# A change to a kernel

A Trainium2 kernel in Tile for eight cores. Each change is traced through the code before it is run; then its result is given, and at the end why.

## The reference

~~~python
import jax, jax.numpy as jnp
from jax import lax
import numpy as np
D_MODEL = 2048
BATCH = 1
SEQ = 256
DEPTH = 1
HEAD_DIM = 128
N_HEADS_MOBA = D_MODEL // (2 * HEAD_DIM)
N_HEADS_FOX = D_MODEL // (2 * HEAD_DIM)
MOBA_WIDTH = N_HEADS_MOBA * HEAD_DIM
FOX_WIDTH = N_HEADS_FOX * HEAD_DIM
MOBA_BLOCK = 256
MOBA_TOPK = 3
MOBA_Q_CHUNK = 64
FOX_Q_BLOCK = 128
D_FF = 4 * D_MODEL
RMS_EPS = 1e-6
IN_WIDTHS = (MOBA_WIDTH, MOBA_WIDTH, MOBA_WIDTH,
             FOX_WIDTH, FOX_WIDTH, FOX_WIDTH,
             N_HEADS_FOX,
             D_MODEL, D_MODEL)
D_IN = sum(IN_WIDTHS)
kernel_name = "moba_fox_gated_hybrid_layer"
def rms_norm(x, g):
    xf = x.astype(jnp.float32)
    y = xf * lax.rsqrt(jnp.mean(xf * xf, axis=-1, keepdims=True) + RMS_EPS)
    return (y * g.astype(jnp.float32)).astype(x.dtype)
def split_heads(t, n_heads):
    b, s, _ = t.shape
    return t.reshape(b, s, n_heads, HEAD_DIM).transpose(0, 2, 1, 3)
def merge_heads(t):
    b, h, s, d = t.shape
    return t.transpose(0, 2, 1, 3).reshape(b, s, h * d)
def to_chunks(a, c):
    a = a.reshape(a.shape[:2] + (a.shape[2] // c, c) + a.shape[3:])
    return jnp.moveaxis(a, 2, 0)
def from_chunks(a):
    a = jnp.moveaxis(a, 0, 2)
    return a.reshape(a.shape[:2] + (a.shape[2] * a.shape[3],) + a.shape[4:])
def alibi_slopes(n_heads):
    return jnp.exp2(-8.0 * jnp.arange(1, n_heads + 1, dtype=jnp.float32) / n_heads)
def moba_attention(q, k, v):
    b, h, s, d = q.shape
    s_pad = -(-s // MOBA_BLOCK) * MOBA_BLOCK
    pad = ((0, 0), (0, 0), (0, s_pad - s), (0, 0))
    q, k, v = jnp.pad(q, pad), jnp.pad(k, pad), jnp.pad(v, pad)
    nb = s_pad // MOBA_BLOCK
    n_sel = min(MOBA_TOPK, nb)
    scale = HEAD_DIM ** -0.5
    slopes = alibi_slopes(h)[None, :, None]
    kb = k.reshape(b, h, nb, MOBA_BLOCK, d)
    vb = v.reshape(b, h, nb, MOBA_BLOCK, d)
    kmean = jnp.mean(kb.astype(jnp.float32), axis=3)
    gate = jnp.einsum('bhtd,bhnd->bhtn', q.astype(jnp.float32), kmean)
    q_blk = jnp.arange(s_pad) // MOBA_BLOCK
    past = jnp.arange(nb)[None, :] < q_blk[:, None]
    gate = jnp.where(past, gate, -jnp.inf)
    top_vals, sel = lax.top_k(gate, n_sel)
    valid = jnp.isfinite(top_vals)
    bi = jnp.arange(b)[:, None, None, None]
    hi = jnp.arange(h)[None, :, None, None]
    blk_off = jnp.arange(MOBA_BLOCK)
    def chunk(args):
        ci, qc, selc, validc = args
        q_pos = ci * MOBA_Q_CHUNK + jnp.arange(MOBA_Q_CHUNK)
        own = (ci * MOBA_Q_CHUNK) // MOBA_BLOCK
        k_own = lax.dynamic_index_in_dim(kb, own, axis=2, keepdims=False)
        v_own = lax.dynamic_index_in_dim(vb, own, axis=2, keepdims=False)
        dist_own = (q_pos[:, None] - (own * MOBA_BLOCK + blk_off)[None, :])
        s_own = jnp.einsum('bhcd,bhsd->bhcs', qc, k_own).astype(jnp.float32) * scale
        s_own = s_own - slopes[..., None] * jnp.abs(dist_own).astype(jnp.float32)
        s_own = jnp.where(dist_own >= 0, s_own, -jnp.inf)
        k_sel = kb[bi, hi, selc]
        v_sel = vb[bi, hi, selc]
        s_sel = jnp.einsum('bhcd,bhcjsd->bhcjs', qc, k_sel).astype(jnp.float32) * scale
        sel_pos = selc[..., None] * MOBA_BLOCK + blk_off
        dist_sel = jnp.abs(q_pos[None, None, :, None, None] - sel_pos).astype(jnp.float32)
        s_sel = s_sel - slopes[..., None, None] * dist_sel
        s_sel = jnp.where(validc[..., None], s_sel, -jnp.inf)
        c, j = selc.shape[2], selc.shape[3]
        scores = jnp.concatenate([s_sel.reshape(b, h, c, j * MOBA_BLOCK), s_own], axis=-1)
        p = jax.nn.softmax(scores, axis=-1).astype(v.dtype)
        p_sel = p[..., :j * MOBA_BLOCK].reshape(b, h, c, j, MOBA_BLOCK)
        p_own = p[..., j * MOBA_BLOCK:]
        return (jnp.einsum('bhcjs,bhcjsd->bhcd', p_sel, v_sel)
                + jnp.einsum('bhcs,bhsd->bhcd', p_own, v_own))
    nc = s_pad // MOBA_Q_CHUNK
    out = lax.map(chunk, (jnp.arange(nc), to_chunks(q, MOBA_Q_CHUNK),
                          to_chunks(sel, MOBA_Q_CHUNK), to_chunks(valid, MOBA_Q_CHUNK)))
    return from_chunks(out)[:, :, :s]
def forgetting_attention(q, k, v, f_logit, b_forget):
    b, h, s, d = q.shape
    scale = HEAD_DIM ** -0.5
    log_f = jax.nn.log_sigmoid(f_logit.astype(jnp.float32) + b_forget.astype(jnp.float32))
    c = jnp.cumsum(log_f, axis=1).transpose(0, 2, 1)
    key_pos = jnp.arange(s)
    def chunk(args):
        ci, qc, cq = args
        sc = jnp.einsum('bhcd,bhsd->bhcs', qc, k).astype(jnp.float32) * scale
        sc = sc + cq[..., None] - c[:, :, None, :]
        q_pos = ci * FOX_Q_BLOCK + jnp.arange(FOX_Q_BLOCK)
        sc = jnp.where(q_pos[:, None] >= key_pos[None, :], sc, -jnp.inf)
        p = jax.nn.softmax(sc, axis=-1).astype(v.dtype)
        return jnp.einsum('bhcs,bhsd->bhcd', p, v)
    nc = s // FOX_Q_BLOCK
    cq = c.reshape(b, h, nc, FOX_Q_BLOCK).transpose(2, 0, 1, 3)
    out = lax.map(chunk, (jnp.arange(nc), to_chunks(q, FOX_Q_BLOCK), cq))
    return from_chunks(out)
def setup_float32(seed: int = 0) -> dict:
    key = jax.random.key(0)
    ks = jax.random.split(key, 11)
    f32 = jnp.float32
    def normal(k, shape, scale):
        return jax.random.normal(k, shape, f32) * scale
    return {
        "x": normal(ks[0], (BATCH, SEQ, D_MODEL), 1.0),
        "norm_mix_g": 1.0 + normal(ks[1], (D_MODEL,), 0.02),
        "w_in": normal(ks[2], (D_MODEL, D_IN), D_MODEL ** -0.5),
        "b_forget": 2.0 + normal(ks[3], (N_HEADS_FOX,), 0.5),
        "w_proj_a": normal(ks[4], (MOBA_WIDTH, D_MODEL), MOBA_WIDTH ** -0.5),
        "w_proj_b": normal(ks[5], (FOX_WIDTH, D_MODEL), FOX_WIDTH ** -0.5),
        "w_out": normal(ks[6], (D_MODEL, D_MODEL), D_MODEL ** -0.5),
        "norm_mlp_g": 1.0 + normal(ks[7], (D_MODEL,), 0.02),
        "w_up": normal(ks[8], (D_MODEL, D_FF), D_MODEL ** -0.5),
        "w_down": normal(ks[9], (D_FF, D_MODEL), D_FF ** -0.5),
        "norm_final_g": 1.0 + normal(ks[10], (D_MODEL,), 0.02),
    }
def reference_float32(x, norm_mix_g, w_in, b_forget, w_proj_a, w_proj_b, w_out,
              norm_mlp_g, w_up, w_down, norm_final_g):
    split_idx = list(np.cumsum(IN_WIDTHS)[:-1])
    for _ in range(DEPTH):
        hn = rms_norm(x, norm_mix_g)
        z = hn @ w_in
        q_a, k_a, v_a, q_b, k_b, v_b, f_logit, g_a, g_b = jnp.split(z, split_idx, axis=-1)
        a = moba_attention(split_heads(q_a, N_HEADS_MOBA), split_heads(k_a, N_HEADS_MOBA),
                           split_heads(v_a, N_HEADS_MOBA))
        bfx = forgetting_attention(split_heads(q_b, N_HEADS_FOX), split_heads(k_b, N_HEADS_FOX),
                                   split_heads(v_b, N_HEADS_FOX), f_logit, b_forget)
        a = merge_heads(a) @ w_proj_a
        bfx = merge_heads(bfx) @ w_proj_b
        merged = jax.nn.sigmoid(g_a) * a + jax.nn.sigmoid(g_b) * bfx
        x = x + merged @ w_out
        hm = rms_norm(x, norm_mlp_g)
        x = x + jnp.square(jax.nn.relu(hm @ w_up)) @ w_down
    return rms_norm(x, norm_final_g)
_drawn_inputs = setup_float32
def setup_float32(seed=0):
    import zlib
    import numpy as np
    out = dict(_drawn_inputs(seed))
    spreads = {}
    factors = {'norm_mix_g': 5.752, 'norm_mlp_g': 3.209, 'norm_final_g': 2.87}
    for name, (base, spread) in spreads.items():
        noise = np.random.default_rng([zlib.crc32(name.encode()), seed]).standard_normal(out[name].shape)
        drawn = base * np.exp(spread * noise) if base else spread * noise
        out[name] = __import__('jax').numpy.asarray(drawn.astype(out[name].dtype))
    for name, factor in factors.items():
        out[name] = (out[name] * factor).astype(out[name].dtype)
    return out
def setup_inputs():
    return {k: jnp.asarray(v).astype(jnp.bfloat16) for k, v in setup_float32(0).items()}
def reference(**inputs):
    out = reference_float32(**{k: v.astype(jnp.float32) for k, v in inputs.items()})
    return jax.tree.map(lambda v: v.astype(jnp.bfloat16), out)
~~~

## The kernel

This version passes the check below. Parts that the changes do not touch are left out, as marked.

~~~python
import numpy as np
import ml_dtypes
from concourse import mybir, bass
BF = mybir.dt.bfloat16
F32 = mybir.dt.float32
ALU = mybir.AluOpType
ACT = mybir.ActivationFunctionType
AX = mybir.AxisListType
D = 2048
KT = 16
EPS = 1e-6
SCALE = 128.0 ** -0.5
NEG = -1e30
ALL = ("core_a", "core_b", "hbm")
def input_shard_spec():
    return {
        "w_proj_a": (None, ALL),
        "w_proj_b": (None, ALL),
        "w_out": (None, ALL),
        "norm_mlp_g": (ALL,),
        "w_up": (None, ALL),
        "w_down": (ALL, None),
    }
def _consts():
    bf = ml_dtypes.bfloat16
    p = np.arange(128)
    ident = np.eye(128, dtype=np.float32)
    tri = (p[:, None] <= p[None, :]).astype(np.float32)
    mask = np.where(p[None, :] <= p[:, None], 0.0, NEG).astype(np.float32)
# ... lines 30 to 37 stand in the diff
        if c < 4:
            par[c, 0] = 2.0 ** -(2 * c + 1)
            par[c, 1] = 2.0 ** -(2 * c + 2)
        else:
            par[c, 2] = -1.0
            par[c, 3] = -1.0
    return early, late, par
def kernel(tc, ins, outs):
    nc = tc.nc
    x = ins["x"]
    w_in = ins["w_in"]
    out = outs[0]
    early_np, late_np, par_np = _consts()
    early_d = nc.inline_tensor(early_np, name="c_early")
    late_d = nc.inline_tensor(late_np, name="c_late")
    par_d = nc.inline_tensor(par_np, name="c_par")
    V, S, T = nc.vector, nc.scalar, nc.tensor
    with (
        tc.sbuf_pool(name="w", bufs=1) as wp,
        tc.sbuf_pool(name="act", bufs=1) as ap,
        tc.sbuf_pool(name="tmp", bufs=2) as tp,
        tc.psum_pool(name="ps", bufs=8) as pp,
        tc.manual_schedule(engines={mybir.EngineType.PE, mybir.EngineType.DVE, mybir.EngineType.Activation, mybir.EngineType.SP}),
    ):
        def bank(name):
            return pp.tile([128, 512], F32, name=name, tag="ps")
        queued = []
        held = {}
        def wait_for(inst, name, why):
            tc.add_manual_dep(inst, name, mybir.DependencyInfo(mybir.DependencyClass.Sync, mybir.DependencyReason.DATA), reason=why)
        def mark(name, i):
            for inst in held.get(name, ()):
# ... lines 70 to 91 stand in the diff
        wpb = wp.tile([128, 8, 256], BF, name="wpb")
        wo = wp.tile([128, KT, 256], BF, name="wo")
# ... lines 94 to 101 stand in the diff
        xv = x[0, :, :].rearrange("(h p) d -> p h d", p=128)
        def load_x(c):
            load(x_sb[:, :, c * 512:(c + 1) * 512], xv[:, :, c * 512:(c + 1) * 512])
        def load_w(c, js):
            ks = slice(4 * c, 4 * c + 4)
            for j in js:
                load(wq[:, ks, j * 256:(j + 1) * 256], w3[:, ks, bass.ds(qoff + j * 1024, 256)])
        load_x(0)
        load(early[:, 0:128], early_d[:, 0:128])
        load(gst[0:16, :], ins["norm_mix_g"][:].rearrange("(k p) -> k p", p=128))
# ... lines 112 to 128 stand in the diff
        for j in range(2):
            for c in range(4):
                ks = slice(c * 4, c * 4 + 4)
                load(wg[:, ks, j, :], w3[:, ks, bass.ds(pid_sp * 256 + 6152 + j * 2048, 256)])
        for wt, nm in ((wpa, "w_proj_a"), (wpb, "w_proj_b")):
# ... lines 134 to 140 stand in the diff
            load(wo[:, ks, :], ins["w_out"][:, :].rearrange("(k p) n -> p k n", p=128)[:, ks, :],
                 after={0: "o_src0", 2: "o_src1"}.get(c))
        wu3 = ins["w_up"][:, :].rearrange("(k p) n -> p k n", p=128)
        for c in range(16):
            ks, fs = slice(c % 8 * 2, c % 8 * 2 + 2), slice(c // 8 * 512, c // 8 * 512 + 512)
            load(wu[:, ks, fs], wu3[:, ks, fs], after={1: "m_src0", 5: "x2_src0", 8: "x2_src1"}.get(c))
        load(late[:], late_d[:, :])
        load(g3[:], ins["norm_final_g"][:].rearrange("(j c) -> j c", c=256).unsqueeze(0).broadcast_to([16, 8, 256]))
        wd3 = ins["w_down"][:, :].rearrange("(k p) n -> p k n", p=128)
        wdA = wp.tile([128, 6, D], BF, name="wdA", tag="wA")
        wdB = wp.tile([128, 2, D], BF, name="wdB", tag="wB")
        wd = [wdA[:, f, :] for f in range(6)] + [wdB[:, f, :] for f in range(2)]
        for n in range(4):
            ns = slice(n * 512, n * 512 + 512)
            for c in range(0, 6, 2):
                load(wdA[:, c:c + 2, ns], wd3[:, c:c + 2, ns])
            load(wdB[:, :, ns], wd3[:, 6:8, ns])
        groups = [list(range(8))]
        o_src = [ap.tile([128, 256], BF, name=f"o_src{h}") for h in range(2)]
        o_all = [ap.tile([128, 8, 256], BF, name=f"o_all{h}") for h in range(2)]
        m_src = [ap.tile([128, 256], BF, name=f"m_src{h}") for h in range(2)]
        m_all = ap.tile([128, 8, 256], BF, name="m_all")
        m_half = [ap.tile([128, 8, 128], BF, name=f"m_half{t}") for t in range(2)]
        x2_src = [ap.tile([128, 256], BF, name=f"x2_src{h}") for h in range(2)]
        x2_all = [ap.tile([128, 8, 256], BF, name=f"x2_all{h}") for h in range(2)]
        xr_src = [ap.tile([128, 256], BF, name=f"xr_src{h}") for h in range(2)]
        xr_own = [ap.tile([128, 256], BF, name=f"xr_own{h}") for h in range(2)]
        rs_src0 = ap.tile([128, D], BF, name="rsh_src")
        rs_own0 = ap.tile([128, 8, 256], BF, name="rsh_own")
        rs_src = [ap.tile([128, 512], BF, name=f"rs_src{n}") for n in range(4)]
# ... lines 171 to 179 stand in the diff
                s = cc.sems[sem_i[0]]
                sem_i[0] += 1
                inc = cc.remote_dma_broadcast_einops(dst, src, remote_sem=s, repeat="R p f -> S p R f")
                cc.wait_inc(s, inc, acquire=[dst])
            def a2a(dst, src, pattern="R (S t) f -> S (R t) f"):
                s = cc.sems[sem_i[0]]
                sem_i[0] += 1
                inc = cc.remote_dma_broadcast_einops(dst, src, remote_sem=s, rearrange=pattern)
                cc.wait_inc(s, inc, acquire=[dst])
            warm = ap.tile([128, 256], BF, name="warm")
            V.memset(warm[:], 1.0)
            epsb = ap.tile([128, 1], F32, name="epsb")
            V.memset(epsb[:], EPS)
            wps = bank("wps")
            for _ in range(10):
                T.matmul(wps[:, 0:256], lhsT=warm[:, 0:128], rhs=warm[:], start=True, stop=True)
            gT = ap.tile([128, 16], F32, name="gT")
            def gain_cols():
                gps = bank("gps")
# ... lines 199 to 207 stand in the diff
                for k in range(2):
                    for h in range(2):
                        T.transpose(tpsb[:, k, h * 128:(h + 1) * 128], x_sb[:, h, (kk0 + k) * 128:(kk0 + k + 1) * 128], ident)
                if kk0 == 0:
                    gain_cols()
                for k in range(2):
                    kk = kk0 + k
                    if kk0 % 4 == 0:
                        V.tensor_scalar_mul(xT[:, kk, :], tpsb[:, k, :], gT[:, kk:kk + 1])
                    else:
                        S.activation(xT[:, kk, :], tpsb[:, k, :], ACT.Copy, scale=gT[:, kk:kk + 1])
            def x_squares(c):
                for h in range(2):
                    sq = tp.tile([128, 512], BF, name="sq")
                    S.activation(sq[:], x_sb[:, h, c * 512:(c + 1) * 512], ACT.Square, accum_out=ss[:, h, c:c + 1])
            def x_chunk(c):
                x_tiles(4 * c)
                x_tiles(4 * c + 2)
                x_squares(c)
            def q_mm(kk, j):
# ... lines 228 to 238 stand in the diff
                    for kk in range(4 * c, 4 * c + 4):
                        q_mm(kk, j)
# ... lines 241 to 264 stand in the diff
            rqh = ap.tile([128, 2], BF, name="rqh")
            rql = ap.tile([128, 2], BF, name="rql")
# ... lines 267 to 272 stand in the diff
                for rx in (rqh, rql):
                    T.matmul(r_ps[:, h * 128:(h + 1) * 128], lhsT=rx[:, h:h + 1].broadcast_to([128, 128]), rhs=ident,
                             start=rx is rqh, stop=rx is rql)
            q_chunk(3)
            tg = [[ap.tile([128, 256], F32, name=f"tg{h}{j}") for j in range(2)] for h in range(2)]
            g_ps = {}
            def gate_steps():
                for j, h in ((0, 0), (1, 0), (0, 1), (1, 1)):
                    ps = bank("g_ps")
                    g_ps[j, h] = ps
# ... lines 283 to 289 stand in the diff
                for _ in range(n):
                    next(steps, None)
            def gate_out(j, h):
                V.tensor_tensor(tg[h][j][:].rearrange("p (a b) -> p a b", b=128), g_ps[j, h][:, 0:256].rearrange("p (a b) -> p a b", b=128),
                                rbc[:, h * 128:(h + 1) * 128].unsqueeze(1).broadcast_to([128, 2, 128]), ALU.mult)
                S.activation(tg[h][j][:], tg[h][j][:], ACT.Tanh, scale=0.5 / SCALE ** 0.5)
            z = ap.tile([128, 2, 2], F32, name="z")
            vt = ap.tile([128, 2, 256], BF, name="vt")
            for h in range(2):
                V.scalar_tensor_tensor(z[:, h, :], v_ps[h][:, 256:258], rstd[:, h:h + 1], bfg[:], ALU.mult, ALU.add)
            rbc = ap.tile([128, 256], F32, name="rbc")
            V.tensor_copy(rbc[:], r_ps[:, 0:256])
            za = ap.tile([128, 2, 2], F32, name="za")
            S.activation(za[:], z[:], ACT.Abs)
            S.activation(za[:], za[:], ACT.Exp, scale=-1.0)
            S.activation(za[:], za[:], ACT.Ln, bias=1.0)
            qT = ap.tile([128, 2, 2, 128], F32, name="qT")
            kT = ap.tile([128, 2, 2, 128], F32, name="kT")
            q4 = q_ps[:].rearrange("p (t h n) -> p t h n", t=2, h=2)
            k4 = k_ps[:].rearrange("p (t h n) -> p t h n", t=2, h=2)
            def evac(dst, src, h):
                V.tensor_tensor(dst[:, :, h, :], src[:, :, h, :],
                                rbc[:, h * 128:(h + 1) * 128].unsqueeze(1).broadcast_to([128, 2, 128]), ALU.mult)
            evac(qT, q4, 0)
            evac(qT, q4, 1)
            lf = ap.tile([128, 2, 2], F32, name="lf")
            lt = ap.tile([128, 2, 2], F32, name="lt")
            lfh = ap.tile([128, 2, 2], BF, name="lfh")
            lfl = ap.tile([128, 2, 2], BF, name="lfl")
            slope = par[:, 0:2].unsqueeze(1).broadcast_to([128, 2, 2])
            V.scalar_tensor_tensor(lt[:], z[:], 0.0, za[:], ALU.min, ALU.subtract)
            V.scalar_tensor_tensor(lf[:], lt[:], par[:, 2:3], slope, ALU.mult, ALU.add)
            V.scalar_tensor_tensor(lfh[:], lt[:], par[:, 2:3], slope, ALU.mult, ALU.add)
            V.tensor_tensor(lfl[:], lf[:], lfh[:], ALU.subtract)
            for h in range(2):
                S.activation(vt[:, h, :], v_ps[h][:, 0:256], ACT.Copy, scale=rstd[:, h:h + 1])
            evac(kT, k4, 0)
            evac(kT, k4, 1)
            s_ps = [bank("s_ps0"), bank("s_ps1")]
            s3 = [s_ps[0][:, 0:256].rearrange("p (h j) -> p h j", h=2), s_ps[1][:].rearrange("p (h j) -> p h j", h=2)]
            pr = [ap.tile([128, 2, 256], BF, name=f"pr{h}") for h in range(2)]
# ... lines 331 to 358 stand in the diff
                V.reciprocal(sm[:], sm[:])
                for hd in range(2):
                    V.tensor_scalar(pr[h][:, hd, 0:n], pr[h][:, hd, 0:n], sm[:, hd:hd + 1], 0.5, ALU.mult, ALU.mult)
            t_ps = {}
            def transp(h):
                t_ps[h] = bank("t_ps")
                tb = t_ps[h][:].bitcast(BF).rearrange("p (h j q) -> p h j q", h=2, q=128)
                for hd in range(2):
                    for j in range(h + 1):
                        T.transpose(tb[:, hd, j, :], pr[h][:, hd, j * 128:(j + 1) * 128], ident)
                if h == 0:
                    S.activation(pT[h][:, :, 0:1, :], tb[:, :, 0:1, :], ACT.Copy)
                else:
                    V.tensor_copy(pT[h][:], tb[:, :, 0:2, :])
            def pv(h):
                o_ps = bank("o_ps")
                for hd in range(2):
                    for j in range(h + 1):
                        T.matmul(o_ps[:, hd * 128:(hd + 1) * 128], lhsT=vt[:, j, hd * 128:(hd + 1) * 128], rhs=pT[h][:, hd, j, :],
                                 start=j == 0, stop=j == h)
                mark(f"o_src{h}", V.tensor_copy(o_src[h][:], o_ps[:, 0:256]))
                gather(o_all[h][:], o_src[h][:])
            def proj(h):
                p_ps = [[bank(f"p_ps{ab}{t}") for t in range(2)] for ab in range(2)]
                o4 = o_all[h][:].rearrange("p r (a b) -> p (r a) b", b=128)
                tt = [tp.tile([128, 256], F32, name=f"tt{ab}") for ab in range(2)]
                for t in range(2):
                    cs = slice(t * 128, (t + 1) * 128)
                    for ab in range(2):
                        wsb = wpa if ab == 0 else wpb
                        ps = p_ps[ab][t][:, 0:128]
                        for kk in range(8):
                            T.matmul(ps, lhsT=wsb[:, kk, cs], rhs=o4[:, ab * 8 + kk, :], start=kk == 0, stop=kk == 7)
                        V.scalar_tensor_tensor(tt[ab][:, cs], tg[h][ab][:, cs], 1.0, ps, ALU.add, ALU.mult)
                    last = V.tensor_tensor(m_src[h][:, cs], tt[0][:, cs], tt[1][:, cs], ALU.add)
                    if h == 1:
                        gather(m_half[t][:], m_src[h][:, cs])
# ... lines 396 to 407 stand in the diff
            pv(0)
            normalize(1, sm1)
            fill(20)
            transp(1)
# ... lines 412 to 431 stand in the diff
                w_ps = [bank("w_ps0"), bank("w_ps1")]
                for t in range(2):
                    wps = w_ps[t][:, 0:128]
                    T.matmul(wps, lhsT=x_own[:, h, t * 128:(t + 1) * 128], rhs=ident, start=True, stop=False)
                    for i in range(KT):
                        a, r = i // 8, i % 8
                        T.matmul(wps, lhsT=wo[:, 2 * r + a, t * 128:(t + 1) * 128],
                                 rhs=m4[:, r, a, :] if h == 0 else m_half[a][:, r, :], start=False, stop=i == KT - 1)
                    if t == 0:
                        S.activation(x2_src[h][:, 0:128], wps, ACT.Copy, scale=gT2[:, 0:1])
                    else:
                        mark(f"x2_src{h}", V.tensor_scalar_mul(x2_src[h][:, 128:256], wps, gT2[:, 1:2]))
                gather(x2_all[h][:], x2_src[h][:])
                S.activation(x2r[h][:, 0, :], w_ps[0][:, 0:128], ACT.Copy)
                V.tensor_copy(x2r[h][:, 1, :], w_ps[1][:, 0:128])
            def own_rows(h):
                xt_ps = bank("xt_ps")
                xtb = xt_ps[:].bitcast(BF)
                for t in range(2):
                    T.transpose(xtb[:, t * 128:(t + 1) * 128], x2r[h][:, t, :], ident)
                V.tensor_copy(xr_src[h][:], xtb[:, 0:256])
                a2a(xr_own[h][:], xr_src[h][:], "R (S t) f -> S (t R) f")
            own_rows(0)
            u = [ap.tile([128, 8, 128], BF, name=f"u{h}") for h in range(2)]
            for f2, h in ((0, 0), (0, 1), (1, 0), (1, 1)):
                x4 = x2_all[h][:].rearrange("p r (a b) -> p (r a) b", b=128)
                h_ps = bank("h_ps")
                order = [(f, kk) for f in range(4) for kk in range(KT)]
                if h == 0:
                    order.sort(key=lambda i: i[1])
                for i, (f, kk) in enumerate(order):
                    ff = f2 * 4 + f
                    T.matmul(h_ps[:, f * 128:(f + 1) * 128], lhsT=wu[:, kk, ff * 128:(ff + 1) * 128], rhs=x4[:, kk, :],
                             start=i == 0 if h == 0 else kk == 0, stop=kk == KT - 1, skip_group_check=h == 0)
                hr = tp.tile([128, 512], BF, name="hr")
                S.activation(hr[:], h_ps[:], ACT.Relu)
                V.tensor_tensor(u[h][:, f2 * 4:f2 * 4 + 4, :].rearrange("p a b -> p (a b)"), hr[:], hr[:], ALU.mult)
                if f2 == 0 and h == 0:
                    own_rows(1)
            grpf = ap.tile([128, 128], F32, name="grpf")
            V.tensor_copy(grpf[:], late[:, 136:264])
            xq = [ap.tile([128, 256], (F32, BF)[h], name=f"xq{h}") for h in range(2)]
            eq = [ap.tile([128, 1], F32, name=f"eq{h}") for h in range(2)]
            y_ps = bank("y_ps")
            def own_stats(h):
                sq = tp.tile([128, 256], BF, name="sq3")
                sr = tp.tile([128, 1], F32, name="sr")
                S.activation(sq[:], xr_own[h][:], ACT.Square, accum_out=sr[:])
                return sr
            def own_scale(h, sr):
                rr_ps = bank("rr_ps")
                T.matmul(rr_ps[:, 0:1], lhsT=grpf[:], rhs=sr[:], start=True, stop=True)
                q = tp.tile([128, 1], F32, name="q")
                V.tensor_scalar(q[:], rr_ps[:, 0:1], 1.0 / D, EPS, ALU.mult, ALU.add)
                V.tensor_scalar(eq[h][:], q[:], q[:], EPS, ALU.mult, ALU.mult)
                V.tensor_scalar_mul(xq[h][:], xr_own[h][:], q[:])
            shared_sem, shared_inc = [], []
            def down(h, n, mid=None):
                if h == 1 and n == 3:
                    for lo, w in ((0, 256), (256, 128), (384, 128)):
                        d_ps = bank("d_ps")
                        o = n * 512 + lo
                        for ff in range(8):
                            T.matmul(d_ps[:, 0:w], lhsT=u[h][:, ff, :], rhs=wd[ff][:, o:o + w], start=ff == 0, stop=ff == 7)
                        cs = slice(lo, lo + w)
                        if lo < 384:
                            S.activation(rs_src[n][:, cs], d_ps[:, 0:w], ACT.Copy)
                        else:
                            mark("rs_last", V.tensor_copy(rs_src[n][:, cs], d_ps[:, 0:w]))
                        if lo != 256:
                            cs = slice(256 if lo else 0, 512 if lo else 256)
                            a2a(rs_own[n][:, cs], rs_src[n][:, cs])
                    return
                d_ps = bank("d_ps")
                for ff in range(8):
                    T.matmul(d_ps[:], lhsT=u[h][:, ff, :], rhs=wd[ff][:, n * 512:(n + 1) * 512], start=ff == 0, stop=ff == 7)
                    if mid and ff == 5:
                        mid()
                dst = rs_src[n][:] if h else rs_src0[:, n * 512:(n + 1) * 512]
                if n % 2:
                    S.activation(dst, d_ps[:], ACT.Copy)
                else:
                    V.tensor_copy(dst, d_ps[:])
                if h == 1:
                    if n in (0, 2):
                        shared_inc.clear()
                        shared_sem.clear()
                        shared_sem.append(cc.sems[sem_i[0]])
                        sem_i[0] += 1
                    shared_inc.append(cc.remote_dma_broadcast_einops(rs_own[n][:], rs_src[n][:], remote_sem=shared_sem[0],
                                                                     rearrange="R (S t) f -> S (R t) f"))
                    if n > 0:
                        cc.wait_inc(shared_sem[0], sum(shared_inc), acquire=[rs_own[i][:] for i in ((0, 1) if n == 1 else (2,))])
                elif n == 3:
                    a2a(rs_own0[:], rs_src0[:].rearrange("p (j f) -> p j f", j=8), "R (S t) j f -> S (t j) R f")
            def reduce_rows(n):
                for i in range(2):
                    j = n * 2 + i
                    T.matmul(y_ps[:, 0:256], lhsT=late[:, 7 - j:135 - j], rhs=rs_own[n][:, i * 256:(i + 1) * 256],
                             start=False, stop=j == 7)
            def sum_rows():
# ... lines 533 to 535 left out
                V.tensor_tensor(a4[:], rs_own0[:, 0:4, :], rs_own0[:, 4:8, :], ALU.add)
                V.tensor_tensor(a2[:], a4[:, 0:2, :], a4[:, 2:4, :], ALU.add)
                V.tensor_tensor(y0[:], a2[:, 0, :], xq[0][:], ALU.add)
                V.tensor_tensor(y0[:], y0[:], a2[:, 1, :], ALU.add)
                return y0[:]
            def final_a(y):
                sq = tp.tile([128, 256], BF, name="sq4")
                ss_ = tp.tile([128, 1], F32, name="ss4")
                S.activation(sq[:], y, ACT.Square, accum_out=ss_[:])
                xg = tp.tile([128, 256], BF, name="xg")
                V.tensor_tensor(xg[:], y, g3[:], ALU.mult)
                return xg, ss_
            def final_b(h, xg, ss_):
                z_ps = bank("z_ps")
                T.matmul(z_ps[:, 0:1], lhsT=grpf[:], rhs=ss_[:], start=True, stop=True)
                r3 = tp.tile([128, 1], F32, name="r3")
                S.activation(r3[:], z_ps[:, 0:1], ACT.Ln, scale=1.0 / D, bias=eq[h][:])
                S.activation(r3[:], r3[:], ACT.Exp, scale=-0.5)
# ... lines 554 to 557 left out
                for i in range(pieces):
                    ps = slice(i * n, (i + 1) * n)
                    gather(f_all[h][ps], f_src[h][ps])
                for i in range(pieces):
                    ps = slice(i * n, (i + 1) * n)
                    st = (nc.sync if i % 2 == 0 else nc.scalar).dma_start(out=ov[ps], in_=f_all[h][ps])
                    if h == 0:
                        held["rs_last"] = [st.ins]
# ... lines 566 to 573 left out
            T.matmul(y_ps[:, 0:256], lhsT=ident, rhs=xq[1][:], start=True, stop=False)
# ... lines 575 to 582 left out
~~~

## The check

Each version is built for the chip and then run in the instruction-level simulator with its race detector on. The run must end, and the outputs must be finite and agree with the reference within bounds. A version can fail by a data race, a semaphore race, a deadlock, NaN or inf, wrong values, a read of memory that it has not written, or a refusal by the build. The simulator fills memory that was never written with NaN and refuses most reads of bytes that still belong to an earlier tile. Tile gives a tile its slot at its first write; tiles of one tag take their slots in the order in which the code first writes them, while other ready work may be reordered; a deadlock over slots is found when the kernel is built. The race detector takes semaphore waits and drains, with what follows from them, as order. Queue order serves between TensorE's matmuls and transposes, except in the row-tile case below; on another engine it does not order a compute instruction's write after an earlier compute instruction's read, whatever the distance. It also counts as data races, when nothing orders them, two engines on one PSUM bank and 32-partition quadrant, reads included; two matmuls from different row tiles of one tiling mode into one bank and quadrant; and two Pool instructions in which different Q7 cores both read or both write the same 16 partitions, the cores being counted from each operand's start partition. A wait on an engine's compute instruction covers its earlier compute instructions. Most reads of SBUF or PSUM bytes last written under another tensor's name are refused, padding included.

## Change 1, to the kernel above

~~~diff
--- before.py
+++ after.py
@@ -30,8 +30,7 @@
     base = np.zeros((128, 136), np.float32)
     base[p, 7 + (p % 16) * 8] = 1.0
     grp = (p[:, None] // 8 == p[None, :] // 8).astype(np.float32)
-    after = -(p[:, None] > p[None, :]).astype(np.float32)
-    early = np.concatenate([ident, tri, after, mask], axis=1).astype(bf)
+    early = np.concatenate([ident, tri, mask], axis=1).astype(bf)
     late = np.concatenate([base, grp], axis=1).astype(bf)
     par = np.zeros((8, 4), np.float32)
     for c in range(8):
@@ -70,22 +69,26 @@
                 wait_for(inst, i.ins.name, "exchange first")
         def load(dst, src, after=None):
             i = nc.sync.dma_start(out=dst, in_=src, allow_slow_non_contiguous=True)
-            depth = 7 if len(queued) < 24 else 4
+            depth = 5 if len(queued) < 24 else 4
             if len(queued) >= depth:
                 wait_for(i.ins, queued[-depth].name, "bounded load queue")
             if after:
                 held.setdefault(after, []).append(i.ins)
             queued.append(i.ins)
-        early = ap.tile([128, 512], BF, name="early")
+        early = ap.tile([128, 384], BF, name="early")
         late = ap.tile([128, 264], BF, name="late")
         par = ap.tile([128, 4], F32, name="par")
         bfg = ap.tile([128, 2], BF, name="bfg")
         gst = ap.tile([128, 128], BF, name="gst")
         gst2 = ap.tile([2, 128], BF, name="gst2")
+        gmy = ap.tile([1, 128], BF, name="gmy")
         g3 = ap.tile([128, 256], BF, name="g3")
-        x_sb = ap.tile([128, 2, D], BF, name="x_sb")
+        x_sb = ap.tile([128, 2, D // 2], BF, name="x_sb")
+        x_my = ap.tile([128, 2, 128], BF, name="x_my")
         x_own = ap.tile([128, 2, 256], BF, name="x_own")
-        xT = ap.tile([128, KT, 256], BF, name="xT")
+        xT = ap.tile([128, 8, 256], BF, name="xT")
+        xm_src = ap.tile([128, 260], BF, name="xm_src")
+        xm_all = ap.tile([128, 8, 260], BF, name="xm_all")
         wq = wp.tile([128, KT, 770], BF, name="wq", tag="wA")
         wg = wp.tile([128, KT, 2, 256], BF, name="wg", tag="wB")
         wpa = wp.tile([128, 8, 256], BF, name="wpa")
@@ -94,8 +97,7 @@
         wu = wp.tile([128, KT, 1024], BF, name="wu")
         ident = early[:, 0:128]
         tri = early[:, 128:256]
-        after = early[:, 256:384]
-        mask = early[:, 384:512]
+        mask = early[:, 256:384]
         nc.scalar.preload_act_table_set("natural_log_exp_and_others")
         pid_act = nc.scalar.partition_id()
         w3 = w_in[:, :].rearrange("(k p) n -> p k n", p=128)
@@ -112,17 +114,22 @@
         qoff_act = pid_act * 256 + (pid_act // 4) * 2048
         for j in range(2):
             nc.scalar.dma_start(out=wq[:, 0:4, j * 256:(j + 1) * 256], in_=w3[:, 0:4, bass.ds(qoff_act + j * 1024, 256)])
+            if j == 0:
+                nc.scalar.dma_start(out=x_my[:], in_=xv[:, :, bass.ds(pid_act * 128 + 1024, 128)])
+        nc.scalar.dma_start(out=gmy[:], in_=ins["norm_mix_g"][bass.ds(pid_act * 128 + 1024, 128)].unsqueeze(0))
         pid_sp = nc.sync.partition_id()
         qoff = pid_sp * 256 + (pid_sp // 4) * 2048
         load_x(1)
-        load(wq[:, :, 768:770], w3[:, :, bass.ds(6144 + (pid_sp % 4) * 2, 2)])
+        def load_f(ks):
+            load(wq[:, ks, 768:770], w3[:, ks, bass.ds(6144 + (pid_sp % 4) * 2, 2)])
+        load_f(slice(0, 4))
         load_w(0, (2,))
         load_w(1, (0, 1))
-        load_x(2)
+        load_f(slice(4, 16))
+        load(gst2[:], ins["norm_mlp_g"][:].rearrange("(k p) -> k p", p=128))
         load_w(1, (2,))
-        load_x(3)
         load_w(2, (0, 1, 2))
-        load(early[:, 128:512], early_d[:, 128:512])
+        load(early[:, 128:384], early_d[:, 128:384])
         load(par[:], par_d[bass.ds(pid_sp, 1), :].broadcast_to([128, 4]))
         load(bfg[:], ins["b_forget"][bass.ds((pid_sp % 4) * 2, 2)].unsqueeze(0).broadcast_to([128, 2]))
         load_w(3, (2, 0, 1))
@@ -134,7 +141,6 @@
             for c in range(2):
                 ks = slice(c * 4, c * 4 + 4)
                 load(wt[:, ks, :], ins[nm][:, :].rearrange("(k p) n -> p k n", p=128)[:, ks, :])
-        load(gst2[:], ins["norm_mlp_g"][:].rearrange("(k p) -> k p", p=128))
         load(x_own[:], xv[:, :, bass.ds(pid_sp * 256, 256)])
         for c in range(4):
             ks = slice(c * 4, c * 4 + 4)
@@ -171,9 +177,9 @@
         rs_own = [ap.tile([128, 512], BF, name=f"rs_own{n}") for n in range(4)]
         f_src = [ap.tile([128, 256], BF, name=f"f_src{h}") for h in range(2)]
         f_all = [ap.tile([128, 8, 256], BF, name=f"f_all{h}") for h in range(2)]
-        shared = o_all + [m_all] + m_half + x2_all + xr_own + [rs_own0] + rs_own + f_all
+        shared = [xm_all] + o_all + [m_all] + m_half + x2_all + xr_own + [rs_own0] + rs_own + f_all
         with (
-            tc.collective(replica_groups=groups, shared_outs=[t[:] for t in shared], sems=20) as cc,
+            tc.collective(replica_groups=groups, shared_outs=[t[:] for t in shared], sems=21) as cc,
         ):
             sem_i = [0]
             def gather(dst, src):
@@ -199,9 +205,11 @@
                 gpsb = gps[:].bitcast(BF)
                 T.transpose(gpsb[:, 0:16], gst[0:16, :], early[0:16, 0:16])
                 V.tensor_copy(gT[:], gpsb[:, 0:16])
+            def xt(kk):
+                return xT[:, kk, :] if kk < 8 else xm_all[:, kk - 8, 0:256]
             q_ps, k_ps = bank("q_ps"), bank("k_ps")
             v_ps = [bank("v_ps0"), bank("v_ps1")]
-            ss = ap.tile([128, 2, 4], F32, name="ss")
+            ss = ap.tile([128, 2, 2], F32, name="ss")
             def x_tiles(kk0):
                 tps = bank("tps")
                 tpsb = tps[:].bitcast(BF).rearrange("p (k t) -> p k t", t=256)
@@ -228,11 +236,11 @@
                 ps = (q_ps, k_ps)[j]
                 for t in range(2):
                     o = j * 256 + t * 128
-                    T.matmul(ps[:, t * 256:(t + 1) * 256], lhsT=wq[:, kk, o:o + 128], rhs=xT[:, kk, :],
+                    T.matmul(ps[:, t * 256:(t + 1) * 256], lhsT=wq[:, kk, o:o + 128], rhs=xt(kk),
                              start=kk == 0 and t == 0, stop=kk == KT - 1, skip_group_check=True)
             def v_mm(kk):
                 for h in range(2):
-                    T.matmul(v_ps[h][:, 0:258], lhsT=xT[:, kk, h * 128:(h + 1) * 128], rhs=wq[:, kk, 512:770],
+                    T.matmul(v_ps[h][:, 0:258], lhsT=xt(kk)[:, h * 128:(h + 1) * 128], rhs=wq[:, kk, 512:770],
                              start=kk == 0, stop=kk == KT - 1)
             def q_chunk(c):
                 for j in range(2):
@@ -241,24 +249,40 @@
             def v_chunk(c):
                 for kk in range(4 * c, 4 * c + 4):
                     v_mm(kk)
+            gps = bank("gps")
+            gpsb = gps[:].bitcast(BF)
+            gown = ap.tile([128, 1], F32, name="gown")
+            gT2 = ap.tile([128, 2], F32, name="gT2")
             x_tiles(0)
             x_tiles(2)
             x_squares(0)
-            for kk0 in (0, 2):
-                for j in range(2):
-                    for kk in (kk0, kk0 + 1):
-                        q_mm(kk, j)
+            for j in range(2):
+                for kk in range(4):
+                    q_mm(kk, j)
+                if j == 0:
+                    mps = bank("mps")
+                    mpsb = mps[:].bitcast(BF)
+                    for h in range(2):
+                        T.transpose(mpsb[:, h * 128:(h + 1) * 128], x_my[:, h, :], ident)
+                    T.transpose(gpsb[:, 16:17], gmy[:], early[0:1, 0:1])
+                    V.tensor_copy(gown[:], gpsb[:, 16:17])
+                    V.tensor_scalar_mul(xm_src[:, 0:256], mpsb[:, 0:256], gown[:])
+                    for h in range(2):
+                        sqm = tp.tile([128, 128], BF, name="sqm")
+                        S.activation(sqm[:], x_my[:, h, :], ACT.Square, accum_out=xm_src[:, 256:260].bitcast(F32)[:, h:h + 1])
+                    gather(xm_all[:], xm_src[:])
             x_chunk(1)
             v_chunk(0)
             q_chunk(1)
-            x_chunk(2)
+            T.transpose(gpsb[:, 32:34], gst2[:], early[0:2, 0:2])
+            V.tensor_copy(gT2[:], gpsb[:, 32:34])
             v_chunk(1)
-            x_chunk(3)
-            q_chunk(2)
-            v_chunk(2)
             rstd = ap.tile([128, 2], F32, name="rstd")
             sst = ap.tile([128, 2], F32, name="sst")
+            ssm = ap.tile([128, 2], F32, name="ssm")
             V.tensor_reduce(sst[:], ss[:], axis=AX.X, op=ALU.add)
+            V.tensor_reduce(ssm[:], xm_all[:, :, 256:260].bitcast(F32).rearrange("p r h -> p h r"), axis=AX.X, op=ALU.add)
+            V.tensor_tensor(sst[:], sst[:], ssm[:], ALU.add)
             S.activation(rstd[:], sst[:], ACT.Ln, scale=1.0 / D, bias=epsb[:])
             S.activation(rstd[:], rstd[:], ACT.Exp, scale=-0.5)
             rq = ap.tile([128, 2], F32, name="rq")
@@ -267,6 +291,8 @@
             V.tensor_scalar_mul(rq[:], rstd[:], SCALE ** 0.5)
             V.tensor_scalar_mul(rqh[:], rstd[:], SCALE ** 0.5)
             V.tensor_tensor(rql[:], rq[:], rqh[:], ALU.subtract)
+            q_chunk(2)
+            v_chunk(2)
             v_chunk(3)
             r_ps = bank("r_ps")
             for h in range(2):
@@ -283,7 +309,7 @@
                     for t in range(2):
                         for kk in range(KT):
                             T.matmul(ps[:, t * 128:(t + 1) * 128], lhsT=wg[:, kk, j, t * 128:(t + 1) * 128],
-                                     rhs=xT[:, kk, h * 128:(h + 1) * 128], start=kk == 0, stop=kk == KT - 1)
+                                     rhs=xt(kk)[:, h * 128:(h + 1) * 128], start=kk == 0, stop=kk == KT - 1)
                             yield
             steps = gate_steps()
             def fill(n):
@@ -331,28 +357,34 @@
             pT = [ap.tile([128, 2, 2, 128], BF, name=f"pT{h}") for h in range(2)]
             def bcast(t, h, hd):
                 return t[:, h, hd:hd + 1].broadcast_to([128, 128])
+            c_ps = bank("c_ps")
+            c4 = c_ps[:].rearrange("p (b h j) -> p b h j", b=2, h=2)
+            mask2 = mask.unsqueeze(1).broadcast_to([128, 2, 128])
+            nb0 = ap.tile([128, 2, 128], F32, name="nb0")
+            nb1 = ap.tile([128, 2, 256], F32, name="nb1")
+            def decays():
+                for b in range(2):
+                    for hd in range(2):
+                        for lx in (lfh, lfl):
+                            T.matmul(c4[:, b, hd, :], lhsT=bcast(lx, b, hd), rhs=tri, start=lx is lfh, stop=lx is lfl)
+                V.tensor_tensor(nb0[:], c4[:, 0, :, :], mask2, ALU.add)
+                S.activation(nb1[:, :, 0:128], c4[:, 0, :, :], ACT.Copy)
+                for hd in range(2):
+                    V.scalar_tensor_tensor(nb1[:, hd, 128:256], c4[:, 1, hd, :], nb1[:, hd, 127:128], mask, ALU.add, ALU.add)
             def scores(h):
                 n = 128 * (h + 1)
-                d = h * 128
-                for hd in range(2):
-                    T.matmul(s3[h][:, hd, d:d + 128], lhsT=ident, rhs=mask, start=hd == 0, stop=False, skip_group_check=True)
                 for hd in range(2):
                     T.matmul(s3[h][:, hd, 0:n], lhsT=qT[:, hd, h, :], rhs=kT[:, hd, 0:h + 1, :].rearrange("p a b -> p (a b)"),
-                             start=False, stop=False, skip_group_check=True)
-                for hd in range(2):
-                    for lx in (lfh, lfl):
-                        T.matmul(s3[h][:, hd, 0:128], lhsT=bcast(lx, 0, hd), rhs=after if h else tri, start=False,
-                                 stop=h == 0 and lx is lfl, skip_group_check=True)
-                        if h == 1:
-                            T.matmul(s3[h][:, hd, 128:256], lhsT=bcast(lx, 1, hd), rhs=tri, start=False,
-                                     stop=lx is lfl, skip_group_check=True)
+                             start=True, stop=True)
             def softmax(h):
                 n = 128 * (h + 1)
+                lg = tp.tile([128, 2, 256], F32, name="lg")
                 mx = tp.tile([128, 2], F32, name="mx")
-                V.tensor_reduce(mx[:], s3[h][:, :, 0:n], axis=AX.X, op=ALU.max, negate=True)
                 sm = tp.tile([128, 2], F32, name="sm")
+                V.tensor_tensor(lg[:, :, 0:n], s3[h][:, :, 0:n], (nb0, nb1)[h][:], ALU.add)
+                V.tensor_reduce(mx[:], lg[:, :, 0:n], axis=AX.X, op=ALU.max, negate=True)
                 for hd in range(2):
-                    S.activation(pr[h][:, hd, 0:n], s3[h][:, hd, 0:n], ACT.Exp, bias=mx[:, hd:hd + 1], accum_out=sm[:, hd:hd + 1])
+                    S.activation(pr[h][:, hd, 0:n], lg[:, hd, 0:n], ACT.Exp, bias=mx[:, hd:hd + 1], accum_out=sm[:, hd:hd + 1])
                 return sm
             def normalize(h, sm):
                 n = 128 * (h + 1)
@@ -396,12 +428,13 @@
                 mark(f"m_src{h}", last)
                 if h == 0:
                     gather(m_all[:], m_src[h][:])
-            fill(13)
+            fill(10)
+            decays()
             scores(0)
             sm0 = softmax(0)
+            scores(1)
+            fill(14)
             normalize(0, sm0)
-            scores(1)
-            fill(3)
             transp(0)
             sm1 = softmax(1)
             fill(10)
@@ -412,20 +445,15 @@
             gate_out(0, 0)
             fill(11)
             pv(1)
-            fill(19)
+            fill(13)
             gate_out(1, 0)
             proj(0)
-            fill(20)
+            fill(18)
             gate_out(0, 1)
             fill(32)
             gate_out(1, 1)
             nc.scalar.preload_act_table_set("natural_log_exp_and_others")
             proj(1)
-            gps2 = bank("gps2")
-            gpsb2 = gps2[:].bitcast(BF)
-            T.transpose(gpsb2[:, 0:2], gst2[:], early[0:2, 0:2])
-            gT2 = ap.tile([128, 2], F32, name="gT2")
-            V.tensor_copy(gT2[:], gpsb2[:, 0:2])
             x2r = [ap.tile([128, 2, 128], BF, name=f"x2r{h}") for h in range(2)]
             for h in range(2):
                 m4 = m_all[:].rearrange("p r (a b) -> p r a b", b=128)
~~~

### Trace

1. Hunks in order.
 - `_consts`: `after` dropped, so `early` is 384 columns.
 - `load`: depth 7 becomes 5. Tiles `gmy`, `x_my`, `xm_src` [128,260] and `xm_all` [128,8,260] are added; `x_sb` and `xT` are halved.
 - `mask` moves to 256:384.
 - The ACT queue gains two DMAs. `load_x(2)` and `load_x(3)` go, `load_f` is split, and `gst2` moves up.
 - `shared` gains `xm_all`; `sems` goes from 20 to 21.
 - `xt(kk)` and `ss` [128,2,2]; q, v and gate matmuls read `xt`.
 - Startup: outer bank `gps`, bank `mps`, one new gather, `gT2` moved up, `ssm` added.
 - Attention: bank `c_ps`, tiles `nb0`, `nb1`, `lg`, function `decays`; `scores` and `softmax` rewritten.
 - Fill counts and the place of `normalize(0)` change; `gps2` is removed.

2. Constants. The columns are ident 0:128, tri 128:256, mask 256:384. The loads `early[:, 0:128]` and `early[:, 128:384]` cover all 384. `grp` still feeds `late`. No printed line uses the old `after` slice, and the `after` in `load` is its own parameter. Closed.

3. Load queue. Each load waits on the one five back (four later), which is always earlier on the same queue, so no cycle arises there. Held loads such as `wo` chunk 0 wait for `o_src0`. That copy needs wq, early, par, bfg and wg, all queued earlier, and `gst2` now precedes it as well. `load_f(slice(0, 4))` and `load_f(slice(4, 16))` together write `wq[:, 0:16, 768:770]`. Closed.

4. Who covers x? `load_x(0)` and `load_x(1)` fill `x_sb` columns 0:1024. `x_tiles` runs with kk0 = 0, 2, 4, 6, so the last slice is 7*128:8*128 = 896:1024, inside the tile. `xT` index 7 is its last. `x_squares` with c = 0, 1 fills `ss[:, h, 0:2]`, all of it, before the reduce. The other half is `x_my` at `pid_act * 128 + 1024`: core 0 gets 1024:1152 and core 7 gets 1920:2048. `xt(kk)` reads rank `kk - 8`, so kk=8 is core 0's piece and kk=15 core 7's. The gather pattern "R p f -> S p R f" gives partition, rank, free, which matches `[128, 8, 260]`. Features and weights line up.

5. The gain for that piece. `gmy` [1,128] is transposed with `early[0:1, 0:1]` into `gpsb[:, 16:17]`: K=1, M=128, N=1. Is an odd count harmful? The Trainium skill's PSUM page says a transpose of 2-byte elements writes whole 4-byte words and pairs a lone last slot with zero. Column 16 starts a word (byte 32), so column 17 becomes zero and nobody reads it. `gst2` goes to 32:34, an aligned pair. All row starts are partition 0, so no second row tile writes that bank. Whether the builder takes a one-column transpose is not printed; the operands otherwise have the shapes of the 16- and 2-row ones.

6. `gps` naming: `gain_cols` makes its own local `gps`, so the outer `gpsb` is a different tile. The outer bank is written by the `gmy` transpose, read by `V.tensor_copy(gown...)`, written by the `gst2` transpose and read for `gT2`. All are tracked accesses to one tile. `gT2` is later read by the `x2_src` scaling, after its write. Closed.

7. `xm_src`. V writes 0:256 and S writes 256:260 as two fp32 accumulators, h=0 and h=1. Byte offset 512 is a multiple of 4. The two columns fill all 8 bytes, so all 260 elements are written before `gather(xm_all[:], xm_src[:])`. Accumulation is fp32. On the read side, `xm_all[:, :, 256:260].bitcast(F32)` has row step 260 bf16 = 130 fp32, start 128 fp32, inner count 2; the rearrange puts ranks last and X sums eight of them. The sum over 2048 columns is 1024 from `ss` plus 8*128 from `ssm`. Correct.

8. Can fp32 halves travelling as bf16 make a NaN? A low half may have an exponent of all ones when viewed as bf16. The exchange performs no arithmetic, since source and destination are both BF, so the bytes arrive unchanged and the fp32 view is finite. Whether the simulator objects to such a pattern inside a copy is not stated; this stays a small risk.

9. Semaphores. The new gather is one more single-use `sem_i` step, and `sems` rises by exactly one. Later users each shift by one. `xm_all` is in `shared`, written once, with `acquire=[dst]` before the reads. Each core sends its piece without needing `xm_all`, so cores cannot wait in a ring. Closed.

10. Startup banks in first-write order: wps, tps(0), inner gps, tps(2), q_ps, mps, outer gps, k_ps. That makes eight. The ninth, tps(4), needs a slot that wps or an earlier tps frees without any later PE work. The long holders are q, k, v0, v1 and gps, five in all. `q_mm` now runs kk 0..3 for j=0 and then j=1. The start at kk=0,t=0 clears the bank bits, and t=1 then overwrites where bits are clear. No deadlock.

11. Attention banks. `fill(10)` holds g00; then c_ps, s_ps0 and s_ps1. After `fill(14)` there are 24 steps; transp(0) adds t_ps; `fill(10)` reaches 34 and opens g10; pv(0) adds o_ps. That is seven even if c_ps and s_ps0 were not yet freed. The earlier q, k, v and r banks are emptied by V and S work placed before. At `proj(0)` there are four p_ps plus g01. Closed.

12. Fill totals: 10+14+10+20 = 54 before `gate_out(0, 0)`, which needs 32; +11+13 = 78 before `gate_out(1, 0)`, which needs 64; +18 = 96 before `gate_out(0, 1)`, exactly 96; +32 = 128. All groups finish before they are read.

13. `decays` arithmetic. The lhsT broadcast with `tri` gives every row the sum of lf for k<=j. `nb0` is C0_j plus mask. `nb1` first half is C0_j; the second is C1_j + C0_127 + mask. The old version used `after`, that is C0_j minus the block total, against C1_j. The difference is one constant per row, which softmax removes. For the MoBA cores lf is the slope, giving slope*(j+1), which matches ALiBi up to a row constant. The largest bias is about 128, harmless in fp32, and the masked -1e30 stays finite.

14. Do the starts in `c_ps` damage a sum? For each (b, hd) the lfh matmul starts and lfl adds at once, and a later start clears only bits of finished groups. In `scores` each head is one closed matmul. The data survive, as the PSUM page says that bits, not data, are cleared.

15. Operands: `nb0` takes one PSUM input and SBUF `mask2`. The `nb1` instruction takes PSUM c4, an fp32 SBUF pointer scalar and SBUF `mask`. `lg` takes s3 and an SBUF tile. One PSUM tensor input each, all starting at partition 0. S reads c_ps between two V reads of the same bank. That would collide if unordered, but Tile orders any two engines on one bank of a tensor. Column 127 is written by S before V reads it as a scalar, a tracked cross-engine dependency.

16. `softmax`: `lg` has two slots for two calls, and exactly 0:n is written and read. `sm0` feeds `normalize(0)`, now after `scores(1)`, still before `transp(0)`. Space growth is about 4.6 KiB per partition and the tiles still sum below the limit.

17. Forecast. No fault was followed to a failure. The riskiest new access is the fp32 sums packed in `xm_all[:, :, 256:260]`; it is closed by both `accum_out` columns and by `acquire=[dst]`. What remains is builder or simulator strictness on the one-column transpose and the bitcast payload. A pass is forecast.

Verdict before the run: it passes the check (chance of passing: 77 in 100).

### Result

The version produced NaN or inf.

~~~text
concourse.bass_interp.WorkerFailure: Worker process crashed during simulation: 4 (exit code 1)
Worker 4 raised bass_rust.NonfiniteError: xm_src_120 has 1 nan elements, 0.0030048076923076925%
~~~

## Trying a fix

Step 8 named this risk. `xm_src` has 128*260 = 33280 elements; one NaN is 0.0030048 percent. On worker 4, likely one half of an fp32 sum in `xm_src[:, 256:260]` reads as bf16 NaN. The repair must send numeric bf16 values without losing precision: high parts plus remainders.

~~~diff
--- before.py
+++ after.py
@@ -253,4 +253,5 @@
             gpsb = gps[:].bitcast(BF)
             gown = ap.tile([128, 1], F32, name="gown")
+            ssx = ap.tile([128, 2], F32, name="ssx")
             gT2 = ap.tile([128, 2], F32, name="gT2")
             x_tiles(0)
@@ -270,5 +271,7 @@
                     for h in range(2):
                         sqm = tp.tile([128, 128], BF, name="sqm")
-                        S.activation(sqm[:], x_my[:, h, :], ACT.Square, accum_out=xm_src[:, 256:260].bitcast(F32)[:, h:h + 1])
+                        S.activation(sqm[:], x_my[:, h, :], ACT.Square, accum_out=ssx[:, h:h + 1])
+                    V.tensor_copy(xm_src[:, 256:258], ssx[:])
+                    V.tensor_tensor(xm_src[:, 258:260], ssx[:], xm_src[:, 256:258], ALU.subtract)
                     gather(xm_all[:], xm_src[:])
             x_chunk(1)
@@ -280,8 +283,9 @@
             rstd = ap.tile([128, 2], F32, name="rstd")
             sst = ap.tile([128, 2], F32, name="sst")
-            ssm = ap.tile([128, 2], F32, name="ssm")
+            ssm = ap.tile([128, 4], F32, name="ssm")
             V.tensor_reduce(sst[:], ss[:], axis=AX.X, op=ALU.add)
-            V.tensor_reduce(ssm[:], xm_all[:, :, 256:260].bitcast(F32).rearrange("p r h -> p h r"), axis=AX.X, op=ALU.add)
-            V.tensor_tensor(sst[:], sst[:], ssm[:], ALU.add)
+            V.tensor_reduce(ssm[:], xm_all[:, :, 256:260].rearrange("p r q -> p q r"), axis=AX.X, op=ALU.add)
+            V.tensor_tensor(sst[:], sst[:], ssm[:, 0:2], ALU.add)
+            V.tensor_tensor(sst[:], sst[:], ssm[:, 2:4], ALU.add)
             S.activation(rstd[:], sst[:], ACT.Ln, scale=1.0 / D, bias=epsb[:])
             S.activation(rstd[:], rstd[:], ACT.Exp, scale=-0.5)
~~~

All four extra columns now hold finite bf16 numbers: two rounded sums and their remainders. The receiver adds both in fp32, so the statistic keeps far more precision than one bf16. The payload stays 260 columns and the semaphores are unchanged. The patch adds 16 bytes of tile data per partition (32 with padding) and a V wait on the S sums, without a cycle. A later fault in the rewritten attention, hidden by this early stop, remains the main risk. Chance of passing: 83 in 100.

The patched version passed the check.

The pass bears out step 8's risk and the cure: `xm_src` now holds finite bf16 numbers, and no order is added beyond the V operations' data dependencies. The forecast of a later attention fault did not come true. "without losing precision" is false: each remainder is rounded to bf16 as well, so a little precision is given up, for two extra V operations and a second add. The patched version was not run on a chip.

## Why change 1 failed

The deciding rule comes from the message: a nonfinite element in a tile sent as bf16 fails, whatever an fp32 view of the bytes would hold. Before the change the sums of squares stayed on their core in F32 `ss`, and the printed exchanges carried numbers written as bf16. The push does no arithmetic, so on a chip the bytes would arrive unchanged and the sums stay finite: only the checker objects. The patch really removes the NaN pattern from the bf16 tile, but it mends nothing that would have gone wrong on a chip.

The trace in hindsight. Step 8 found the right place and misjudged it: it wrote that a low half "may have an exponent of all ones", then closed with "this stays a small risk". The rate was assumed, not counted. A bf16 NaN needs eight exponent bits of one and seven mantissa bits not all zero: 127/32768, about 1/258 if the low halves are evenly spread. The printed shapes give 128 partitions × 2 sums, or 256 low halves per core, and 2048 over eight cores. Close to eight NaN patterns are then expected, so a run with none is very unlikely. Step 8 also left open whether the simulator objects, although the check lists NaN or inf as a failure and `xm_src` is declared BF. Step 17 repeated the doubt and closed the access with `accum_out` and `acquire=[dst]`, which settle writing and order but not what the bits mean as bf16. Step 7's arithmetic on the fp32 view holds. Step 13's largest bias of about 128 holds for the MoBA cores only: on the forgetting cores the sums depend on the data, and with `norm_mix_g` scaled by 5.752 they can reach a few hundred, which had no part in this failure. The one-column transpose that steps 5 and 17 doubted is untouched by the patch, and the patched version passed.

To carry over. When a change packs fp32 values through a bitcast into a bf16 tile that is then sent as bf16, count the low halves and multiply by about 1/258; where the check rejects nonfinite elements in the dtype sent, a few hundred sums make a NaN likely.
